# A change to a kernel

A Trainium2 kernel in raw Bass. Each change is traced through the code before it is run; then its result is given, and at the end why.

## The inputs

From the reference program:

~~~python
D_MODEL = 1024
BATCH = 1
SEQ = 512
DEPTH = 2
N_MIXERS = 2
N_META = 16
EXPAND = 2
E_POOL = EXPAND * D_MODEL
POOL_WINDOWS = (2, 4, 8, 16)
N_POOL_GROUPS = len(POOL_WINDOWS)
POOL_GROUP_DIM = E_POOL // N_POOL_GROUPS
E_HGRN = EXPAND * D_MODEL
HGRN_HEAD_DIM = 128
N_HGRN_HEADS = E_HGRN // HGRN_HEAD_DIM
CHUNK = 64
PAD_FRONT = (-N_META) % CHUNK
N_POOL_LAYERS = (DEPTH + 1) // 2
N_HGRN_LAYERS = DEPTH // 2
EPS = 1e-6
N_Q_HEADS = 8
N_KV_HEADS = 2
HEAD_DIM = 64
ATTN_WIDTH = N_Q_HEADS * HEAD_DIM
KV_WIDTH = N_KV_HEADS * HEAD_DIM
WINDOW = 128
ATTN_BLOCK = 128
GMLP_GROUPS = 4
GMLP_GROUP_DIM = 128
GMLP_WIDTH = GMLP_GROUPS * GMLP_GROUP_DIM
CHUNK_2 = 128
SPLITS = (ATTN_WIDTH, KV_WIDTH, KV_WIDTH, ATTN_WIDTH,
          GMLP_WIDTH, GMLP_WIDTH, GMLP_WIDTH, D_MODEL, D_MODEL)
IN_WIDTH = sum(SPLITS)
ALPHA = (2 * DEPTH) ** 0.25
BETA = (8 * DEPTH) ** -0.25
LN_EPS = 1e-5
_drawn_inputs = setup_inputs
def setup_inputs(seed=0):
    out = dict(first_inputs(seed))
    for name, value in second_inputs(seed + 1).items():
        if name != "x":
            out[name + "_2"] = value
    return out
def setup_inputs(seed=0):
    import zlib
    import numpy as np
    out = dict(_drawn_inputs(seed))
    spreads = {}
    factors = {'b_in_2': 8.0,
     'attn_sinks_2': 200.0,
     'gmlp_ln_g_2': 53.878,
     'gmlp_ln_b_2': 50.789,
     'w_spatial_2': 3.029,
     'b_spatial_2': 53.983,
     'b_out_2': 2.807,
     'w_branch_attn_2': 4.01}
    for name, (base, spread) in spreads.items():
        noise = np.random.default_rng([zlib.crc32(name.encode()), seed]).standard_normal(out[name].shape)
        drawn = base * np.exp(spread * noise) if base else spread * noise
        out[name] = __import__('jax').numpy.asarray(drawn.astype(out[name].dtype))
    for name, factor in factors.items():
        out[name] = (out[name] * factor).astype(out[name].dtype)
    return out
~~~

## The kernel

This version passes the check below. Parts that the changes do not touch are left out, as marked.

~~~python
from contextlib import ExitStack
import concourse.bass as bass
from concourse import mybir
F32 = mybir.dt.float32
F32R = mybir.dt.float32r
I32 = mybir.dt.int32
ALU = mybir.AluOpType
ACT = mybir.ActivationFunctionType
AX_X = mybir.AxisListType.X
P = 128
D = 1024
KT = D // P
META = 16
SEQ = 512
T = META + SEQ
TH = T // 2
NG = 4
GT = 4
E = 2048
NH = E // P
CH = SEQ // P
# ... lines 22 to 26 left out
HD = 64
# ... lines 28 to 30 left out
RAW = 2
PIECES = 4
AHEAD = 3
CREDIT = 2
COL2 = {"q": 0, "k": 4, "v": 5, "za": 6, "u": 10, "vg": 14, "zg": 18, "ga": 22, "gg": 30}
# ... lines 36 to 47 left out
def plan_c():
    units, m, u = [], 0, 0
    def add(stage, first, count, kind):
        nonlocal m, u
        for n in range(count):
            half = n % 2 if kind == "k4" else 0
# ... lines 54 to 56 left out
    for stage, count in (("q", 4), ("k", 1), ("v", 1), ("za", 4), ("u", 4)):
# ... lines 58 to 60 left out
    for half in range(2):
# ... lines 62 to 67 left out
A_PLAN = plan_a()
C_PLAN, C_PIECES, C_UNITS = plan_c()
A_ITERS, A_PIECES, A_UNITS = 2, 28, len(A_PLAN)
# ... lines 71 to 74 left out
PB, UB = PA + A_ITERS * A_PIECES, UA + A_ITERS * A_UNITS
B_PIECES, B_STEPS = 20, 24
PC, UC = PB + NG * B_PIECES, UB + NG * B_STEPS
def program(nc, a, out):
    with ExitStack() as ctx:
        def sb(name, shape, dt=F32, where=ctx):
            return where.enter_context(nc.sbuf_tensor(name, shape, dt))
        def sem(name):
            return ctx.enter_context(nc.semaphore(name))
# ... lines 84 to 90 left out
        whi = [sb(f"whi{s}", [P, 1024], F32R) for s in range(PIECES)]
# ... lines 92 to 102 left out
        with ExitStack() as in_a:
# ... lines 104 to 114 left out
            ga = sb("ga", [P, GT, T], where=in_a)
# ... lines 116 to 144 left out
        bvg = sb("bvg", [P, 512], where=in_c)
        gvg = sb("gvg", [P, 512], where=in_c)
        bevg = sb("bevg", [P, 512], where=in_c)
        bsp = sb("bsp", [P, 4, P], where=in_c)
        sinks = sb("sinks", [P, 8], where=in_c)
# ... lines 150 to 156 left out
        with ExitStack() as made_from:
# ... lines 158 to 160 left out
            zg = sb("zg", [P, 4, SEQ], where=made_from)
# ... lines 162 to 165 left out
        with ExitStack() as before_m:
            kf = sb("kf", [P, SEQ], where=before_m)
            kc = [sb(f"kc{n}", [P, 2, SEQ], where=before_m) for n in range(2)]
            vf = sb("vf", [P, SEQ], where=before_m)
            vtc = sb("vtc", [P, CH, P], where=before_m)
            vn = sb("vn", [P, CH, 512], where=before_m)
# ... lines 172 to 180 left out
        ws = gac[:, 0, :].rearrange("p (g s) -> p g s", g=4)
        raw_landed = [sem(f"raw_landed{s}") for s in range(RAW)]
        hi_ready, lo_ready, lin_done = sem("hi_ready"), sem("lo_ready"), sem("lin_done")
        acc_done = [sem(f"acc_done{s}") for s in range(2)]
# ... lines 185 to 200 left out
        sc_full, sc_done, q_step, k_step = sem("sc_full"), sem("sc_done"), sem("q_step"), sem("k_step")
        kt_full, kt_ready = sem("kt_full"), sem("kt_ready")
        kv_full, st_ready = sem("kv_full"), sem("st_ready")
        o_full, o2_ready, on_ready = sem("o_full"), sem("o2_ready"), sem("on_ready")
        ot_turned, hm_ready, hr_ready = sem("ot_turned"), sem("hm_ready"), sem("hr_ready")
# ... lines 206 to 212 stand in the diff
        apt_full, apt_ready, ao_full = sem("apt_full"), sem("apt_ready"), sem("ao_full")
        ya_ready, yahi_ready, yalo_ready = sem("ya_ready"), sem("yahi_ready"), sem("yalo_ready")
        vgb_ready, vgg_ready, vgn, vgr_ready = (sem("vgb_ready"), sem("vgg_ready"), sem("vgn"),
                                                sem("vgr_ready"))
        mix_full, yg_step = sem("mix_full"), sem("yg_step")
# ... lines 218 to 223 left out
        def wait_apart(eng, name, *waits):
            for s, v in waits:
                eng.wait_ge(s, v)
            eng.sem_inc(passed[name], 1)
        def raw_view(kind, m):
            slot, q = raw[(m // 2) % RAW], m % 2
            if kind == "vg":
                return slot[:, 1024 * q:1024 * (q + 1)].rearrange("p (k n) -> p k n", k=2)
            w = 128 if kind == "k8" else 256
            return slot[:, :].rearrange("p (k n) -> p k n", n=2 * w)[:, :, q * w:(q + 1) * w]
        def piece(bufs, kind, m):
            return bufs[m % PIECES][:, :].rearrange("p (k n) -> p k n", k={"k8": 8, "k4": 4, "vg": 2}[kind])
        def split_hi(act, kind, m, before, landed, freed):
            act.wait_ge(raw_landed[(m // 2) % RAW], landed)
            if freed is not None:
                act.wait_ge(lin_done, freed)
            act.activation(piece(whi, kind, m), raw_view(kind, m), ACT.Copy).then_inc(hi_ready, 1)
        def split_lo(dve, kind, m, before):
            dve.wait_ge(hi_ready, before + m + 1)
            dve.tensor_tensor(piece(wlo, kind, m), raw_view(kind, m), piece(whi, kind, m),
                              ALU.subtract).then_inc(lo_ready, 1)
        def landed_ab(before, m):
            return before * 4 + 16 * (m // 4 + 1)
        def products(pe, dst, stat, mov, first, last):
            pe.matmul(dst, stat[0], mov[0], start=first, stop=False)
            pe.matmul(dst, stat[0], mov[1], start=False, stop=False)
            return pe.matmul(dst, stat[1], mov[0], start=False, stop=last)
        def unit(pe, slot, kind, m, half, K, rhs, tokens, k_wait=None, mid=None):
            hi, lo = piece(whi, kind, m), piece(wlo, kind, m)
            cols = slice(128 * half, 128 * half + 128)
# ... lines 254 to 264 left out
            mm.then_inc(lin_done, 1)
# ... lines 266 to 282 left out
        def weighted_lo(dve, v, k, wcol):
            dve.wait_ge(xhi_ready, 8 * v + k + 1)
            dve.scalar_tensor_tensor(out=xlo[:, k, :], in0=h[:, k, :], scalar=vec1[:, wcol + k:wcol + k + 1],
                                     in1=xhi[:, k, :], op0=ALU.mult, op1=ALU.subtract).then_inc(xlo_ready, 1)
# ... lines 287 to 304 left out
        def inverse_vector(dve, v, src, dst, eps, tokens):
            dve.tensor_scalar(dst, src, eps, None, ALU.add).then_inc(ms_ready, 1)
# ... lines 307 to 326 left out
        def h_after_out(step0, unit0):
            return lambda eng, k: eng.wait_ge(acc_done[k % 2], unit0 // 2 + k // 2 + 1)
# ... lines 329 to 350 left out
        def b_tensor_step(pe, s, pair, par):
            for x in range(2):
# ... lines 353 to 360 left out
                elif s <= LEVELS + 1:
# ... lines 362 to 372 left out
                    for c in range(CH):
                        keys = kb[par][x][:, META + P * c:META + P * c + P]
                        q = qb[par][x][:, P * c:P * c + P]
                        if level == 0:
                            dst = small[:, P * c:P * c + P]
                        else:
                            q = second_halves(q, m)
                            dst = small[:, 64 * c:64 * c + 64].rearrange("p (b m) -> p b m", m=m)
# ... lines 381 to 412 left out
        def b_vector_step(dve, s, pair, par):
            if 1 <= s <= LEVELS + 1:
                level = s - 1
                for x in range(2):
                    dve.wait_ge(sc_full, 16 * pair + 2 * level + x + 1)
                    q = qb[par][x][:, :]
                    if level == 0:
                        dve.tensor_tensor(q, q, fb[par][x][:, META:T], ALU.mult).then_inc(q_step, 1)
# ... lines 421 to 434 left out
                    dst = ab[x][:, :, :].rearrange("p c (b two m) -> p c b two m", two=2, m=m)[:, :, :, 1, :]
# ... lines 436 to 438 left out
            elif s == LEVELS + 3:
                for x in range(2):
# ... lines 441 to 444 left out
                    for c in range(CH - 1):
                        dve.wait_ge(st_ready, 8 * pair + 4 * x + c + 1)
                        dve.scalar_tensor_tensor(out=st[x][:, c + 1, :], in0=st[x][:, c, :],
                                                 scalar=tb[x][128][:, c:c + 1],
                                                 in1=aux[:, x, P * (c + 1):P * (c + 2)],
                                                 op0=ALU.mult, op1=ALU.add).then_inc(st_ready, 1)
# ... lines 451 to 468 left out
        def b_scalar_step(act, s, pair, par):
# ... lines 470 to 481 left out
            elif s == LEVELS + 4:
# ... lines 483 to 497 left out
            elif s == LEVELS + 5:
# ... lines 499 to 510 left out
        def c_base(i):
            return UC + C_STEPS * i
        ATT = [(p, b) for p in range(4) for b in range(CH)]
        STEP_OF = {}
        FREED = {}
        n_steps = 0
        for entry in C_PLAN:
            stage, index, kind, m, half, u = entry
            if kind == "vg":
                for q in range(4):
                    FREED[m + q] = n_steps + q + 1
                n_steps += 4
            else:
                n_steps += 1
                FREED[m] = n_steps
            STEP_OF[stage, index] = n_steps
        C_KIND = {}
        for stage, index, kind, m, half, u in C_PLAN:
            for q in range(4 if kind == "vg" else 1):
                C_KIND[m + q] = kind
        def c_done(i, u):
            return UC // 2 + (C_UNITS // 2) * i + u // 2 + 1
        def c_slots():
            att = pv = 0
            order = []
            for entry in C_PLAN:
                stage, index, kind, m, half, u = entry
                for q in range(4 if kind == "vg" else 1):
                    side = []
                    if stage == "za" and index == 0:
                        side.append(("vtc", 0))
                        side.append(("ws", 0))
                    elif att < len(ATT) and stage in ("za", "u", "vg", "zg", "ga", "gg"):
                        side.append(("att", att))
                        att += 1
                    elif att < len(ATT) + 2 and att >= len(ATT):
                        side.append(("att", att))
                        att += 1
                    if stage in ("gg",) and index < 4:
                        side.append(("mix", index))
# ... lines 551 to 556 stand in the diff
            w = 256 if kind == "k8" else 512
            sp.dma_start(raw[slot][:, :].rearrange("p (k n) -> p k n", n=w), src)\
              .then_inc(raw_landed[slot], 16)
        w_in_a = a["pool_w_in"][0].rearrange("(k p) n -> p k n", p=P)
        w_grp = a["pool_w_grp"][0].rearrange("g (k p) n -> p (g k) n", p=P)
# ... lines 562 to 569 left out
        def _(sp):
            def const(dst, src):
                sp.dma_start(dst, src).then_inc(const_landed, 16)
# ... lines 573 to 578 left out
            const(rows2[BIN:BOUT, :], a["b_in_2"].rearrange("l (k p) -> (l k) p", p=P))
# ... lines 580 to 583 left out
            with sp.Fori(0, A_ITERS) as i:
                n = 0
                for gg in range(2):
                    g = 2 * i + gg
                    srcs = [("k8", w_in_a[:, :, bass.ds(512 * g + 256 * c, 256)]) for c in range(2)]
                    srcs += [("k8", w_in_a[:, :, bass.ds(E + 512 * g + 256 * c, 256)]) for c in range(2)]
                    srcs += [("k4", w_grp[:, bass.ds(GT * g, GT), :])]
                    srcs += [("k4", w_out_a[:, bass.ds(GT * g, GT), 512 * c:512 * c + 512]) for c in range(2)]
                    for kind, src in srcs:
                        load_chunk(sp, n, n % 2, src, kind, PA + A_PIECES * i + 2 * n - 2 + CREDIT)
                        n += 1
            def load_pair(i, part):
                pair, _, before = pair_units(i, part)
                for n, col in enumerate((E, 0, 2 * E, 3 * E)):
                    load_chunk(sp, n, n % 2, w_in_b[:, :, bass.ds(col + 256 * pair, 256)], "k8",
                               before + 2 * n - 2 + CREDIT)
            def load_out_b(g, before):
                for n in range(2):
                    load_chunk(sp, n, n % 2, w_out_b[:, bass.ds(GT * g, GT), 512 * n:512 * n + 512], "k4",
# ... lines 603 to 612 left out
            with sp.Fori(0, DEPTH) as i:
                before = PC + C_PIECES * i
                chunks = []
                for stage, index, kind, m, half, u in C_PLAN:
                    if half or m % 2:
                        continue
                    if kind == "vg":
                        for c in range(2):
                            chunks.append((kind, w_in_c[:, bass.ds(8 * i + 4 * c, 4),
                                                        P * COL2["vg"]:P * COL2["vg"] + 512]))
                    elif stage == "wo":
                        chunks.append((kind, w_out_c[:, bass.ds(8 * i, 8), P * index:P * index + 256]))
                    elif kind == "k4":
                        src = w_bra if stage == "bra" else w_brg
                        chunks.append((kind, src[:, bass.ds(4 * i, 4), P * index:P * index + 512]))
                    else:
                        col = P * (COL2[stage] + index)
                        chunks.append((kind, w_in_c[:, bass.ds(8 * i, 8), col:col + 256]))
                for n, (kind, src) in enumerate(chunks):
                    value = before + CREDIT if n < 2 else before + 2 * n - 2 + CREDIT
                    load_chunk(sp, n, n % 2, src, kind, value)
# ... lines 634 to 639 left out
        def _(pool):
# ... lines 641 to 646 left out
            with pool.Fori(0, NG) as i:
                for par in range(2):
                    pair = 2 * i + par
                    for level in range(1, LEVELS + 1):
                        for x in range(2):
# ... lines 652 to 658 left out
                            pool.tensor_tensor(first_halves(k, m), first_halves(k, m),
                                               both[:, :, 1].unsqueeze(2).to_broadcast([P, n, m]), ALU.mult)\
                                .then_inc(k_step, 1)
                            pool.tensor_tensor(tb[x][2 * m][:, 0:n], both[:, :, 0], both[:, :, 1], ALU.mult)\
                                .then_inc(k_step, 1)
            pool.wait_ge(xlo_ready, 24)
            pool.dma_start(nd[:, :], a["c_nd"]).then_inc(c_landed, 16)
# ... lines 666 to 691 stand in the diff
            pe.transpose(aux2[:, 0, 0:N_V1], rows1[:, :], ident[0:N_V1, 0:N_V1]).then_inc(vec_full, 1)
            pe.transpose(aux2[:, 1, 0:N_V2], rows2[:, :], ident[0:N_V2, 0:N_V2]).then_inc(vec_full, 1)
            pe.wait_ge(x_landed, 16 * (CH + 1))
            for k in range(KT):
                pe.wait_ge(acc_done[k % 2], k // 2)
                for c in range(CH):
                    pe.transpose(acc[k % 2][:, 0, P * c:P * c + P], xt[:, c, P * k:P * k + P], ident[:, :])
                pe.transpose(acc[k % 2][:, 1, 0:META], mt[:, P * k:P * k + P], ident[0:META, 0:META])\
                  .then_inc(lin_done, 1)
# ... lines 701 to 705 left out
            with pe.Fori(0, A_ITERS) as i:
                for u, (gg, stage, n, kind, m, half) in enumerate(A_PLAN):
                    G = 2 * i + gg
                    pe.wait_ge(acc_done[u % 2], UA // 2 + (A_UNITS // 2) * i + u // 2)
# ... lines 710 to 713 left out
                    elif stage == "out":
# ... lines 715 to 718 left out
                    unit(pe, u % 2, kind, m, half, KT if kind == "k8" else GT, rhs, T, k_wait)
            def b_pair(i, part, process):
# ... lines 721 to 727 left out
                for j, (what, x) in enumerate(PAIR_UNITS):
                    pe.wait_ge(acc_done[x], pair_half(part, i) + j // 2)
# ... lines 730 to 735 left out
            def b_out(g, u0h, p0):
                z = lambda k, t0, w: (zhib[:, k, :], zlob[:, k, :])
                for n in range(OUT_UNITS):
                    pe.wait_ge(acc_done[n % 2], u0h + n // 2)
                    pe.wait_ge(lo_ready, p0 + n // 2 + 1 + CREDIT)
                    unit(pe, n % 2, "k4", n // 2, n % 2, GT, z, SEQ,
# ... lines 742 to 753 left out
            def att_tensor(i, s):
                base = 16 * i
                if s < len(ATT):
                    p, b = ATT[s]
                    if s == 0:
                        pe.wait_ge(kd_landed, 64 * i + 64)
                        pe.wait_ge(kz_ready, 4 * i + 4)
# ... lines 761 to 763 left out
                    pe.matmul(aux[:, 0, :].rearrange("p (x k) -> p x k", x=2)[:, :, lo:],
                              qc[:, p, P * b:P * b + P], kc[p // 2][:, :, P * (b - 1) + lo:P * (b + 1)],
# ... lines 766 to 775 left out
                if 2 <= s:
# ... lines 777 to 780 left out
                    for x in range(2):
                        kv = (2 * p + x) // 4
                        for kb_ in range(0 if b else 1, 2):
                            mm = pe.matmul(aux2[HD * x:HD * x + HD, 1, P * b:P * b + P],
                                           vtc[:, b - 1 + kb_, HD * kv:HD * kv + HD],
# ... lines 786 to 788 left out
            def side_tensor(i, what, n):
                if what == "vtc":
                    pe.wait_ge(acc_done[1], c_done(i, 5))
# ... lines 792 to 794 left out
                elif what == "ws":
                    pe.wait_ge(lc_landed, 96 * i + 96)
                    for g in range(4):
                        mm = pe.transpose(aux2[:, 1, P * g:P * g + P], ws[:, g, :], ident[:, :])
                    mm.then_inc(ws_full, 1)
                elif what == "att":
                    if n == 0:
# ... lines 802 to 809 stand in the diff
                    mm.then_inc(mix_full, 1)
            def mean_part(i, k):
                pe.wait_ge(wo_ready, 8 * i + k + 1)
                pe.matmul(aux[:, 1, :], ones_d[:, :], h[:, k, META:T], start=(k == 0),
                          stop=(k == KT - 1)).then_inc(mean_used, 1)
            with pe.Fori(0, DEPTH) as i:
                for (stage, index, kind, m, half, u), q, side in C_ORDER:
                    if q == 0:
                        pe.wait_ge(acc_done[u % 2], c_done(i, u) - 1)
                    pe.wait_ge(lo_ready, PC + C_PIECES * i + m + q + 1 + CREDIT)
                    if stage == "vg":
                        if q == 0:
                            pe.wait_ge(acc_done[1], c_done(i, u + 1) - 1)
                        hi, lo = piece(whi, kind, m + q), piece(wlo, kind, m + q)
# ... lines 824 to 829 left out
                        mm.then_inc(lin_done, 1)
                    else:
# ... lines 832 to 837 left out
                        elif stage == "wo":
# ... lines 839 to 845 left out
                        unit(pe, u % 2, kind, m, half, GT if kind == "k4" else KT, rhs, SEQ, k_wait)
# ... lines 847 to 863 left out
        def _(act):
# ... lines 865 to 871 left out
            for k in range(KT):
                act.wait_ge(acc_done[k % 2], k // 2 + 1)
# ... lines 874 to 876 left out
            for m in range(AHEAD):
                split_hi(act, "k8", m, PA, 16 * (m // 4 + 1), None)
            def a_split(i, m):
                m += AHEAD
                kinds = (["k8"] * 8 + ["k4"] * 6) * 2 + ["k8"] * AHEAD
                freed = [max(n + 1 for n, e in enumerate(A_PLAN) if e[4] == f) for f in range(A_PIECES)]
# ... lines 883 to 888 left out
            with act.Fori(0, A_ITERS) as i:
                for u, (gg, stage, n, kind, m, half) in enumerate(A_PLAN):
                    G, slot = 2 * i + gg, u % 2
                    if stage != "out":
                        act.wait_ge(lin_done, UA + A_UNITS * i + u + 1)
                    if stage == "gate":
                        act.wait_ge(acc_done[slot], UA // 2 + (A_UNITS // 2) * i + u // 2 + 1)
                        if n >= 2:
                            act.wait_ge(ga_ready, 4 * G + n - 1)
                        act.activation(sga[slot][:, :], ga[:, n, :], ACT.Sigmoid).then_inc(siga_ready, 1)
                    last_of_piece = kind == "k8" or half == 1
# ... lines 900 to 903 left out
                    if stage == "grp":
                        act.wait_ge(acc_done[slot], UA // 2 + (A_UNITS // 2) * i + u // 2 + 1)
                        act.activation(zhia[:, n, :], pz[slot][:, :], ACT.Copy).then_inc(zahi_ready, 1)
            for k in range(KT):
                act.wait_ge(acc_done[k % 2], UB // 2 - 4 + k // 2 + 1)
# ... lines 909 to 912 left out
            B_KINDS = ["k8"] * 16 + ["k4"] * 4
            def b_split(p0, m, kind, freed):
                split_hi(act, kind, m % 4, None, 4 * p0 + 16 * (m // 4 + 1), freed)
            def b_pair(i, part, process, after):
# ... lines 917 to 924 left out
                for j, (what, x) in enumerate(PAIR_UNITS):
                    side()
                    if what != "i":
                        act.wait_ge(acc_done[x], pair_half(part, i) + j // 2 + 1)
# ... lines 929 to 934 left out
                    elif what == "q":
                        act.wait_ge(f_ready, 2 * pair + x + 1)
                        act.activation(sgb[x][:, 0:SEQ], qb[par][x][:, :], ACT.Sigmoid).then_inc(sgb_ready, 1)
                    elif what == "g":
                        act.wait_ge(qg_ready, 2 + 4 * pair + x + 1)
                        act.activation(sgb[x][:, 0:SEQ], gb[par][x][:, :], ACT.Sigmoid).then_inc(sgb_ready, 1)
                    m = j + AHEAD
                    b_split(p0, m, "k8" if m < 8 else after, u0 + m - 3)
                    side()
            def b_out_splits(u0, p0, ahead):
                for n in range(1, OUT_UNITS, 2):
                    m = n // 2 + AHEAD
                    if m < 4 or ahead:
                        act.wait_ge(lin_done, u0 + n + 1)
                        freed = u0 if m == 3 else u0 + 2 * (m - 3)
                        b_split(p0, m, "k4" if m < 4 else "k8", freed)
            b_pair(None, "first", None, "k8")
            with act.Fori(0, NG - 1) as i:
                b_pair(i, "odd", (2 * i, 0), "k8")
                b_pair(i, "even", (2 * i + 1, 1), "k4")
                b_out_splits(UB + 24 + B_STEPS * i, PB + 24 + B_PIECES * i, True)
            b_pair(NG - 1, "odd", (2 * (NG - 1), 0), "k4")
            for s in range(STEPS):
# ... lines 958 to 967 stand in the diff
                    p, b = ATT[s]
                    lo, z = (0 if b else P), s % 2
                    act.wait_ge(arow, 4 * (base + s) + 4)
                    for x in range(2):
# ... lines 972 to 983 left out
                if s >= 2 and ATT[s - 2][1] == CH - 1:
                    p = ATT[s - 2][0]
                    act.wait_ge(ya_ready, 1 + 4 * i + p + 1)
                    act.activation(yah[:, p, :], sq[p % 2][:, 0:SEQ], ACT.Copy).then_inc(yahi_ready, 1)
# ... lines 988 to 995 stand in the diff
                    b = bias(COL2[stage] + index) if stage in COL2 else None
                    step = STEP_OF[stage, index] - (3 - q if stage == "vg" else 0)
                    if stage not in ("bra", "brg"):
                        act.wait_ge(lin_done, c_base(i) + step)
                    if stage == "q":
                        act.activation(qc[:, n, :], psum, ACT.Identity, scale=ATT_SCALE,
                                       bias=qbias[:, bass.ds(4 * i + n, 1)]).then_inc(acc_done[slot], 1)
# ... lines 1003 to 1019 stand in the diff
                        act.activation((gac if stage == "ga" else ggc)[:, n, :], psum, ACT.Sigmoid, bias=b)\
                           .then_inc(acc_done[slot], 1)
                    elif stage == "wo":
                        if index >= 2:
                            act.wait_ge(wo_ready, 8 * i + index - 1)
                        act.activation(xn[slot][:, 0:SEQ], psum, ACT.Identity,
                                       bias=vec2[:, bass.ds(BOUT + 8 * i + index, 1)])\
                           .then_inc(acc_done[slot], 1)
# ... lines 1028 to 1038 stand in the diff
                        elif what == "vtc":
                            act.wait_ge(vtc_full, i + 1)
                            act.activation(vtc[:, :, :], aux2[:, 0, :].rearrange("p (c d) -> p c d", c=CH),
                                           ACT.Copy).then_inc(vtc_ready, 1)
                        elif what == "mix":
# ... lines 1044 to 1050 stand in the diff
                        act.activation(mhi[:, index, :], gac[:, n, :], ACT.Copy).then_inc(mhi_ready, 1)
                for k in range(KT):
                    act.wait_ge(xc_ready, 8 * i + k + 1)
                    if k >= 2:
                        act.wait_ge(sq_used, 24 + 8 * i + k - 1)
# ... lines 1056 to 1068 left out
        def _(dve):
            for counted in (zb_ready, asc_ready, ya_ready, yg_step, k_ready, win_step,
# ... lines 1071 to 1078 left out
            for l in range(DEPTH):
                dve.tensor_scalar(qbias[:, 4 * l:4 * l + 4], vec2[:, NIN2 * l:NIN2 * l + 4], ATT_SCALE, None,
                                  ALU.mult).then_inc(vec_ready, 1)
# ... lines 1082 to 1087 left out
            dve.tensor_tensor(lbt[:, 5, :], lbt[:, 3, :], lbt[:, 4, :], ALU.add).then_inc(lb_step, 1)
# ... lines 1089 to 1091 left out
            dve.tensor_tensor(lbt[:, 0, :], lbt[:, 3, :], lbt[:, 6, :], ALU.mult).then_inc(lb_step, 1)
            dve.tensor_tensor(lbt[:, 1, :], lbt[:, 4, :], lbt[:, 6, :], ALU.mult).then_inc(lb_step, 1)
            dve.wait_ge(lb_step, 7)
            dve.tensor_tensor(lbt[:, 2, :], lbt[:, 0, :], lbt[:, 1, :], ALU.add).then_inc(lb_step, 1)
# ... lines 1096 to 1098 left out
            dve.tensor_scalar(oml[:, :], lb[:, :], -1.0, 1.0, ALU.mult, ALU.add).then_inc(lb_step, 1)
            for k in range(KT):
                dve.wait_ge(lin_done, k + 1)
                dve.tensor_copy(h[:, k, META:T], acc[k % 2][:, 0, :])
                dve.tensor_copy(h[:, k, 0:META], acc[k % 2][:, 1, 0:META]).then_inc(acc_done[k % 2], 1)
# ... lines 1104 to 1107 left out
            for m in range(AHEAD):
                split_lo(dve, "k8", m, PA)
# ... lines 1110 to 1113 left out
            def silu_a(G, n):
                dve.wait_ge(siga_ready, 4 * G + n + 1)
                dve.tensor_tensor(ga[:, n, :], ga[:, n, :], sga[n % 2][:, :], ALU.mult).then_inc(ga_ready, 1)
            A_KINDS = (["k8"] * 8 + ["k4"] * 6) * 2 + ["k8"] * AHEAD
            with dve.Fori(0, A_ITERS) as i:
                for u, (gg, stage, n, kind, m, half) in enumerate(A_PLAN):
                    G, slot = 2 * i + gg, u % 2
                    done = UA // 2 + (A_UNITS // 2) * i + u // 2 + 1
                    if stage != "out":
                        dve.wait_ge(lin_done, UA + A_UNITS * i + u + 1)
                    if stage == "v":
                        v, w0 = vpad[slot], 24 * G + 6 * n
                        if n == 0:
                            dve.wait_ge(pads_ready, 4)
                        dve.wait_ge(win_step, 1 + w0 - 6 * min(n, 1))
                        dve.tensor_tensor(halves(v[:, META:META + T]), acc_all(slot), halves(rstd[:, :]),
                                          ALU.mult).then_inc(acc_done[slot], 1)
                        dve.wait_ge(acc_done[slot], done)
# ... lines 1132 to 1135 left out
                        if n:
                            dve.wait_ge(win_step, 1 + w0)
                        dve.tensor_tensor(shifted(spad[0], 0), shifted(v, 1), shifted(v, 0), ALU.add)\
                           .then_inc(win_step, 1)
                        for j, by in enumerate((2, 4, 8)):
                            dve.wait_ge(win_step, 1 + w0 + j + 1)
                            src, dst = spad[j % 2], spad[1 - j % 2]
# ... lines 1143 to 1145 left out
                        dve.wait_ge(win_step, 1 + w0 + 4)
                        dve.tensor_tensor(spad[1][:, META:2 * META], spad[1][:, META:2 * META],
                                          pool_c[:, bass.ds(G, 1), 4:20].rearrange("p g c -> p (g c)"),
                                          ALU.mult).then_inc(win_step, 1)
                        dve.wait_ge(win_step, 1 + w0 + 5)
# ... lines 1151 to 1155 left out
                    elif stage == "gate":
                        dve.tensor_tensor(halves(ga[:, n, :]), acc_all(slot), halves(rstd[:, :]),
                                          ALU.mult).then_inc(acc_done[slot], 1)
                        if n:
                            silu_a(G, n - 1)
                    elif stage == "grp":
# ... lines 1162 to 1166 left out
                        dve.scalar_tensor_tensor(out=halves(pz[slot][:, :]), in0=acc_all(slot),
                                                 scalar=vec1[:, bass.ds(PSC + GT * G + n, 1)],
                                                 in1=halves(ga[:, n, :]), op0=ALU.mult, op1=ALU.mult)\
                           .then_inc(acc_done[slot], 1)
                    else:
                        dve.wait_ge(lin_done, UA + A_UNITS * i + u + 1)
                        dve.tensor_tensor(halves(h[:, n, :]), acc_all(slot), halves(h[:, n, :]), ALU.add)\
                           .then_inc(acc_done[slot], 1)
# ... lines 1175 to 1185 left out
            def b_pair(i, part, process, after):
# ... lines 1187 to 1194 left out
                def finish(j):
                    what, x = PAIR_UNITS[j]
                    col = bass.ds(2 * pair + x, 1)
                    if what == "f":
                        dve.wait_ge(sgb_ready, 6 * pair + x + 1)
                        dve.tensor_scalar(fb[par][x][:, :], sgb[x][:, :], oml[:, col], lb[:, col],
                                          ALU.mult, ALU.add).then_inc(f_ready, 1)
# ... lines 1202 to 1204 left out
                    elif what in "qg":
                        dve.wait_ge(sgb_ready, 6 * pair + (3 if what == "q" else 5) + x)
                        dst = (qb if what == "q" else gb)[par][x]
                        dve.tensor_tensor(dst[:, :], dst[:, :], sgb[x][:, 0:SEQ], ALU.mult)\
                           .then_inc(qg_ready, 1)
                for j, (what, x) in enumerate(PAIR_UNITS):
                    side()
                    dve.wait_ge(lin_done, u0 + j + 1)
                    if what in "fi":
                        dst = (snb if what == "f" else ib[par])[x]
                        if what == "f":
                            dve.wait_ge(k_ready, 1 + 2 * pair)
                        dve.tensor_tensor(halves(dst[:, :]), acc_all(x), halves(rstd[:, :]), ALU.mult)\
                           .then_inc(acc_done[x], 1)
                    else:
                        dst = (qb if what == "q" else gb)[par][x]
                        dve.tensor_tensor(dst[:, :], acc[x][:, 0, :], rstd[:, META:T], ALU.mult)\
                           .then_inc(acc_done[x], 1)
# ... lines 1223 to 1228 left out
            def split_lo_at(p0, m, kind):
                dve.wait_ge(hi_ready, p0 + m + 1)
                dve.tensor_tensor(piece(wlo, kind, m), raw_view(kind, m), piece(whi, kind, m),
                                  ALU.subtract).then_inc(lo_ready, 1)
            def b_out(u0, p0, ahead):
                for n in range(OUT_UNITS):
                    dve.wait_ge(lin_done, u0 + n + 1)
                    dve.tensor_tensor(h[:, n, META:T], acc[n % 2][:, 0, :], h[:, n, META:T], ALU.add)\
                       .then_inc(acc_done[n % 2], 1)
                    m = n // 2 + AHEAD
                    if n % 2 and (m < 4 or ahead):
                        split_lo_at(p0, m, "k4" if m < 4 else "k8")
# ... lines 1241 to 1243 left out
            with dve.Fori(0, NG - 1) as i:
                b_pair(i, "odd", (2 * i, 0), "k8")
                b_pair(i, "even", (2 * i + 1, 1), "k4")
                b_out(UB + 24 + B_STEPS * i, PB + 24 + B_PIECES * i, True)
            b_pair(NG - 1, "odd", (2 * (NG - 1), 0), "k4")
# ... lines 1249 to 1252 left out
            def att_vector(i, s):
                base = 16 * i
                if s < len(ATT):
# ... lines 1256 to 1258 left out
                    for x in range(2):
                        dve.scalar_tensor_tensor(out=sc[z][:, x, lo:], in0=nd[:, lo:], scalar=SLOPES[2 * p + x],
                                                 in1=aux[:, 0, 2 * P * x + lo:2 * P * (x + 1)],
                                                 op0=ALU.mult, op1=ALU.add).then_inc(asc_ready, 1)
# ... lines 1263 to 1265 left out
                    sink = sinks[:, 2 * p:2 * p + 2]
                    dve.tensor_tensor(sm[z][:, 1, :], sm[z][:, 0, :], sink, ALU.max).then_inc(arow, 1)
                    dve.wait_ge(arow, 4 * (base + s) + 2)
                    dve.tensor_scalar(sm[z][:, 2, :], sm[z][:, 1, :], -1.0, None, ALU.mult).then_inc(arow, 1)
                    dve.tensor_tensor(sm[z][:, 3, :], sink, sm[z][:, 1, :], ALU.subtract).then_inc(arow, 1)
            def att_vector_norm(i, s):
                base = 16 * i
                if s < len(ATT):
# ... lines 1274 to 1276 left out
                    dve.tensor_tensor(sm[z][:, 6, :], sm[z][:, 4, :], sm[z][:, 5, :], ALU.add).then_inc(aprob, 1)
# ... lines 1278 to 1280 left out
                    for x in range(2):
                        dve.tensor_scalar(pr[z][:, x, lo:], pr[z][:, x, lo:], sm[z][:, 7, x:x + 1], None,
                                          ALU.mult).then_inc(aprob, 1)
                if s >= 2 and ATT[s - 2][1] == CH - 1:
                    p = ATT[s - 2][0]
                    dve.wait_ge(ao_full, base + s - 1)
                    dve.tensor_tensor(sq[p % 2][:, 0:SEQ], aux2[:, 1, :], za[:, p, :], ALU.mult)\
# ... lines 1288 to 1291 left out
            def mix_vector(i, g):
                y, w0 = xn[g % 2][:, 0:SEQ], 12 * i + 3 * g
                dve.wait_ge(mix_full, 4 * i + g + 1)
                dve.tensor_tensor(y.rearrange("p (c t) -> p c t", c=CH),
                                  aux[:, 1, :].rearrange("p (c t) -> p c t", c=CH),
                                  bsp[:, g:g + 1, :].to_broadcast([P, CH, P]), ALU.add).then_inc(yg_step, 1)
                dve.wait_ge(yg_step, 1 + w0 + 1)
                dve.tensor_tensor(y, y, ug[:, g, :], ALU.mult).then_inc(yg_step, 1)
                dve.wait_ge(yg_step, 1 + w0 + 2)
                dve.tensor_tensor(y, y, zg[:, g, :], ALU.mult).then_inc(yg_step, 1)
# ... lines 1302 to 1308 stand in the diff
                for c in range(CH):
                    wait_apart(dve, "dve", (vgn, w0 + 4 + c))
                    dve.bn_aggr(vgst[:, c, 6:8], vgst[:, c, 0:6]).then_inc(vgn, 1)
                dve.wait_ge(vgn, w0 + 8)
# ... lines 1313 to 1329 stand in the diff
                    c_split(i, m)
                for (stage, index, kind, m, half, u), q, side in C_ORDER:
                    slot, n = u % 2, index % 4
                    psum = acc[slot][:, 0, :]
                    step = c_base(i) + STEP_OF[stage, index]
                    if stage in ("za", "zg"):
                        dve.wait_ge(sigc_ready, 8 * i + (4 if stage == "zg" else 0) + n + 1)
                        dve.scalar_tensor_tensor(out=(za if stage == "za" else zg)[:, n, :], in0=psum,
                                                 scalar=vec2[:, bass.ds(NIN2 * i + COL2[stage] + n, 1)],
                                                 in1=sgc[slot][:, :], op0=ALU.add, op1=ALU.mult)\
                           .then_inc(acc_done[slot], 1)
                    elif stage == "vg" and q == 3:
                        dve.wait_ge(lin_done, step)
                        dve.wait_ge(lc_landed, 96 * i + 96)
                        for c in range(CH):
                            dve.tensor_tensor(vn[:, c, :], acc[c // 2][:, c % 2, :], bvg[:, :], ALU.add)\
                               .then_inc(acc_done[c // 2] if c % 2 else vgb_ready, 1)
                    elif stage == "bra":
                        dve.wait_ge(lin_done, step)
                        dve.tensor_tensor(gac[:, n, :], psum, gac[:, n, :], ALU.mult).then_inc(acc_done[slot], 1)
                    elif stage == "brg":
                        dve.wait_ge(lin_done, step)
                        dve.tensor_tensor(ggc[:, n, :], psum, ggc[:, n, :], ALU.mult).then_inc(acc_done[slot], 1)
                        dve.wait_ge(acc_done[slot], c_done(i, u))
                        dve.tensor_tensor(gac[:, n, :], gac[:, n, :], ggc[:, n, :], ALU.add)\
                           .then_inc(m_ready, 1)
                    elif stage == "wo":
                        dve.wait_ge(acc_done[slot], c_done(i, u))
                        dve.scalar_tensor_tensor(out=h[:, index, META:T], in0=h[:, index, META:T],
                                                 scalar=ALPHA, in1=xn[slot][:, 0:SEQ], op0=ALU.mult,
                                                 op1=ALU.add).then_inc(wo_ready, 1)
# ... lines 1361 to 1363 left out
                    if (kind != "k4" or half == 1) and m + q + AHEAD < C_PIECES:
                        c_split(i, m + q + AHEAD)
                    for what, s in side:
                        if what == "att":
                            att_vector_norm(i, s)
                        elif what == "ws":
                            dve.wait_ge(ws_full, i + 1)
                            dve.tensor_tensor(wst[:, :, :], aux2[:, 1, :].rearrange("p (g t) -> p g t", g=4),
                                              causal[:, None, :].to_broadcast([P, 4, P]), ALU.mult)\
# ... lines 1373 to 1380 stand in the diff
                           .then_inc(mlo_ready, 1)
                dve.wait_ge(mean_used, 8 * i + 8)
                for k in range(KT):
                    dve.tensor_tensor(h[:, k, META:T], h[:, k, META:T], aux[:, 1, :], ALU.subtract)\
# ... lines 1385 to 1387 left out
                def scaled(k):
                    dve.tensor_tensor(h[:, k, META:T], h[:, k, META:T], rstd[:, 0:SEQ], ALU.mult)\
                       .then_inc(ln_t, 1)
                    dve.wait_ge(ln_t, 8 * i + k + 1)
                    dve.tensor_scalar(h[:, k, META:T], h[:, k, META:T], vec2[:, bass.ds(LNG + 8 * i + k, 1)],
                                      vec2[:, bass.ds(LNB + 8 * i + k, 1)], ALU.mult, ALU.add)\
# ... lines 1394 to 1401 left out
_INS = ["x", "meta_tokens", "norm_w", "pool_w_in", "pool_w_grp", "pool_scale", "pool_w_out", "hgrn_w_in",
        "hgrn_lb_logits", "hgrn_o_norm", "hgrn_w_out", "final_norm_w", "w_in_2", "b_in_2", "attn_sinks_2",
        "gmlp_ln_g_2", "gmlp_ln_b_2", "w_spatial_2", "b_spatial_2", "w_branch_attn_2", "w_branch_gmlp_2",
# ... lines 1405 to 1437 left out
~~~

## The check

Each version is built for the chip and then run in the instruction-level simulator with its race detector on. The run must end, and the outputs must be finite and agree with the reference within bounds. A version can fail by a data race, a semaphore race, a deadlock, NaN or inf, wrong values, a read of memory that it has not written, or a refusal by the build. The simulator fills memory that was never written with NaN and refuses most reads of bytes that still belong to an earlier tile. The race detector takes semaphore waits and drains, with what follows from them, as order. Queue order serves between TensorE's matmuls and transposes, except in the row-tile case below; on another engine it does not order a compute instruction's write after an earlier compute instruction's read, whatever the distance. It also counts as data races, when nothing orders them, two engines on one PSUM bank and 32-partition quadrant, reads included; two matmuls from different row tiles of one tiling mode into one bank and quadrant; and two Pool instructions in which different Q7 cores both read or both write the same 16 partitions, the cores being counted from each operand's start partition. A wait on an engine's compute instruction covers its earlier compute instructions. Most reads of SBUF or PSUM bytes last written under another tensor's name are refused, padding included.

## Change 1, to the kernel above

~~~diff
--- before.py
+++ after.py
@@ -206,7 +206,7 @@
         zb_ready, zbhi_ready, zblo_ready = sem("zb_ready"), sem("zbhi_ready"), sem("zblo_ready")
         lc_landed, ws_full, ws_ready = sem("lc_landed"), sem("ws_full"), sem("ws_ready")
         sigc_ready, kd_landed = sem("sigc_ready"), sem("kd_landed")
-        kz_ready = sem("kz_ready")
+        kz_ready, vn_step = sem("kz_ready"), sem("vn_step")
         vtc_full, vtc_ready = sem("vtc_full"), sem("vtc_ready")
         asc_full, asc_ready, arow = sem("asc_full"), sem("asc_ready"), sem("arow")
         aexp, aprob = sem("aexp"), sem("aprob")
@@ -551,6 +551,7 @@
                     order.append((entry, q, side))
             return order
         C_ORDER = c_slots()
+        GA_PIECES = next(e[3] for e in C_PLAN if e[0] == "ga") + AHEAD - 1
         block = ctx.enter_context(nc.Block())
         def load_chunk(sp, n, slot, src, kind, value):
             wait_apart(sp, "sp", (lo_ready, value))
@@ -666,26 +667,19 @@
             pool.dma_start(causal[:, :], a["c_causal"]).then_inc(c_landed, 16)
             with pool.Fori(0, DEPTH) as i:
                 wait_apart(pool, "pool", (lin_done, c_base(i)))
-                def rows(dst, src):
-                    pool.dma_start(dst, src).then_inc(lc_landed, 16)
-                def row(name, w):
-                    return a[name][bass.ds(i, 1), :].to_broadcast([P, w])
-                rows(ws, a["w_spatial_2"].rearrange("l g t s -> t (l g) s")[:, bass.ds(4 * i, 4), :])
-                rows(bvg[:, :], a["b_in_2"][bass.ds(i, 1), P * COL2["vg"]:P * COL2["vg"] + 512]
-                     .to_broadcast([P, 512]))
-                rows(gvg[:, :], row("gmlp_ln_g_2", 512))
-                rows(bevg[:, :], row("gmlp_ln_b_2", 512))
-                rows(bsp[:, :, :].rearrange("p g t -> p (g t)"),
-                     a["b_spatial_2"].rearrange("l g t -> l (g t)")[bass.ds(i, 1), :].to_broadcast([P, 512]))
-                rows(sinks[:, :], row("attn_sinks_2", 8))
                 for kv in range(2):
                     for x in range(2):
                         pool.memset(kc[kv][HD * x:HD * x + HD, 1 - x, :], 0.0).then_inc(kz_ready, 1)
-                wait_apart(pool, "pool", (acc_done[0], c_done(i, 4)))
-                for kv in range(2):
-                    for x in range(2):
-                        pool.dma_start(kc[kv][HD * x:HD * x + HD, x, :], kf[HD * kv:HD * kv + HD, :])\
-                            .then_inc(kd_landed, 16)
+                pool.wait_ge(kz_ready, 4 * i + 4)
+                for m in range(C_PIECES):
+                    split_lo(pool, C_KIND[m], m, PC + C_PIECES * i)
+                    if GA_PIECES <= m < GA_PIECES + CH:
+                        c = m - GA_PIECES
+                        v = vn[:, c, :]
+                        pool.wait_ge(vgn, 14 * i + 11 + c)
+                        pool.tensor_tensor(v, v, gvg[:, :], ALU.mult).then_inc(vn_step, 1)
+                        pool.wait_ge(vn_step, 8 * i + 2 * c + 1)
+                        pool.tensor_tensor(v, v, bevg[:, :], ALU.add).then_inc(vn_step, 1)
         @block.tensor
         def _(pe):
             pe.wait_ge(const_landed, 16 * 11)
@@ -802,8 +796,8 @@
                         pe.wait_ge(vtc_ready, i + 1)
                     att_tensor(i, n)
                 else:
-                    pe.wait_ge(vgn, 22 * i + 22)
-                    pe.wait_ge(yg_step, 1 + 12 * i + 3 * n)
+                    pe.wait_ge(vn_step, 8 * i + 8)
+                    pe.wait_ge(yg_step, 1 + 12 * i + max(3 * n - 2, 0))
                     for c in range(CH):
                         mm = pe.matmul(aux[:, 1, P * c:P * c + P], vn[:, c, P * n:P * n + P], wst[:, n, :],
                                        start=True, stop=True)
@@ -958,10 +952,6 @@
                 b_scalar_step(act, s, 2 * NG - 1, 1)
             b_out_splits(UB + 16 + B_STEPS * (NG - 1), PB + 16 + B_PIECES * (NG - 1), False)
             norm_scalar(act, 2, SEQ, lambda e, k: e.wait_ge(acc_done[k % 2], UC // 2 - 4 + k // 2 + 1))
-            def c_split(i, m):
-                landed = 4 * PC + 16 * (m // 4 + 1) + (16 * 14 if (m // 2) % 2 == 0 else 16 * 13) * i
-                freed = c_base(i) + (FREED[m - PIECES] if m >= PIECES else 0)
-                split_hi(act, C_KIND[m], m, None, landed, freed)
             def att_scalar(i, s):
                 base = 16 * i
                 if s < len(ATT):
@@ -988,8 +978,19 @@
             with act.Fori(0, DEPTH) as i:
                 def bias(col):
                     return vec2[:, bass.ds(NIN2 * i + col, 1)]
-                for m in range(AHEAD):
-                    c_split(i, m)
+                act.wait_ge(lin_done, c_base(i))
+                def rows(dst, src):
+                    act.dma_start(dst, src).then_inc(lc_landed, 16)
+                def row(name, w):
+                    return a[name][bass.ds(i, 1), :].to_broadcast([P, w])
+                rows(ws, a["w_spatial_2"].rearrange("l g t s -> t (l g) s")[:, bass.ds(4 * i, 4), :])
+                rows(bvg[:, :], a["b_in_2"][bass.ds(i, 1), P * COL2["vg"]:P * COL2["vg"] + 512]
+                     .to_broadcast([P, 512]))
+                rows(gvg[:, :], row("gmlp_ln_g_2", 512))
+                rows(bevg[:, :], row("gmlp_ln_b_2", 512))
+                rows(bsp[:, :, :].rearrange("p g t -> p (g t)"),
+                     a["b_spatial_2"].rearrange("l g t -> l (g t)")[bass.ds(i, 1), :].to_broadcast([P, 512]))
+                rows(sinks[:, :], row("attn_sinks_2", 8))
                 for (stage, index, kind, m, half, u), q, side in C_ORDER:
                     slot, n = u % 2, index % 4
                     psum = acc[slot][:, 0, :]
@@ -1003,17 +1004,16 @@
                     elif stage in ("k", "v"):
                         act.activation((kf if stage == "k" else vf)[:, :], psum, ACT.Identity, bias=b)\
                            .then_inc(acc_done[slot], 1)
+                        if stage == "k":
+                            act.wait_ge(acc_done[slot], c_done(i, u))
+                            for kv in range(2):
+                                for x in range(2):
+                                    act.dma_start(kc[kv][HD * x:HD * x + HD, x, :],
+                                                  kf[HD * kv:HD * kv + HD, :]).then_inc(kd_landed, 16)
                     elif stage in ("za", "zg"):
                         act.activation(sgc[slot][:, :], psum, ACT.Sigmoid, bias=b).then_inc(sigc_ready, 1)
                     elif stage == "u":
                         act.activation(ug[:, n, :], psum, ACT.Gelu, bias=b).then_inc(acc_done[slot], 1)
-                    elif stage == "vg" and q == 3:
-                        for c in range(CH):
-                            if c % 2 == 0:
-                                act.wait_ge(vgb_ready, 2 * i + c // 2 + 1)
-                            else:
-                                act.wait_ge(acc_done[c // 2], c_done(i, u + c // 2))
-                            act.activation(vn[:, c, :], vn[:, c, :], ACT.Gelu).then_inc(vgg_ready, 1)
                     elif stage in ("ga", "gg"):
                         if index == 4:
                             act.wait_ge(mlo_ready, 8 * i + 4)
@@ -1028,11 +1028,6 @@
                     for what, s in side:
                         if what == "att":
                             att_scalar(i, s)
-                    if kind != "k4" or half == 1:
-                        if m + q + AHEAD < C_PIECES:
-                            if kind == "k4":
-                                act.wait_ge(lin_done, c_base(i) + step)
-                            c_split(i, m + q + AHEAD)
                     for what, s in side:
                         if what == "att":
                             att_scalar_turned(i, s)
@@ -1044,7 +1039,14 @@
                             act.wait_ge(yg_step, 1 + 12 * i + 3 * s + 3)
                             act.activation(ygh[:, s, :], xn[s % 2][:, 0:SEQ], ACT.Copy).then_inc(yghi_ready, 1)
                     if stage == "vg" and q == 3:
-                        act.wait_ge(vgn, 22 * i + 10)
+                        for c in range(CH):
+                            if c % 2 == 0:
+                                act.wait_ge(vgb_ready, 2 * i + c // 2 + 1)
+                            else:
+                                act.wait_ge(acc_done[c // 2], c_done(i, u + c // 2))
+                            act.activation(vn[:, c, :], vn[:, c, :], ACT.Gelu).then_inc(vgg_ready, 1)
+                    if stage == "zg" and n == 0:
+                        act.wait_ge(vgn, 14 * i + 10)
                         act.activation(vgr[:, :], vgr[:, :], ACT.Sqrt).then_inc(vgr_ready, 1)
                     if stage == "brg":
                         act.wait_ge(m_ready, 8 * i + index + 1)
@@ -1302,7 +1304,7 @@
                 dve.wait_ge(yghi_ready, 4 * i + g + 1)
                 dve.tensor_tensor(ygl[:, g, :], y, ygh[:, g, :], ALU.subtract).then_inc(yglo_ready, 1)
             def vg_norm(i):
-                w0 = 22 * i
+                w0 = 14 * i
                 for c in range(CH):
                     dve.wait_ge(vgg_ready, 4 * i + c + 1)
                     dve.bn_stats(vgst[:, c, 0:6], vn[:, c, :]).then_inc(vgn, 1)
@@ -1313,17 +1315,17 @@
                 dve.tensor_scalar(vgr[:, :], vgst[:, :, 7], LN_EPS, None, ALU.add).then_inc(vgn, 1)
                 dve.wait_ge(vgn, w0 + 9)
                 dve.reciprocal(vgr[:, :], vgr[:, :]).then_inc(vgn, 1)
+            def vg_scale(i):
                 dve.wait_ge(vgr_ready, i + 1)
                 for c in range(CH):
                     v = vn[:, c, :]
                     dve.tensor_scalar(v, v, vgst[:, c, 6:7], vgr[:, c:c + 1], ALU.subtract, ALU.mult)\
                        .then_inc(vgn, 1)
-                    dve.wait_ge(vgn, w0 + 11 + 3 * c)
-                    dve.tensor_tensor(v, v, gvg[:, :], ALU.mult).then_inc(vgn, 1)
-                    dve.wait_ge(vgn, w0 + 12 + 3 * c)
-                    dve.tensor_tensor(v, v, bevg[:, :], ALU.add).then_inc(vgn, 1)
             def c_split(i, m):
-                split_lo(dve, C_KIND[m], m, PC + C_PIECES * i)
+                landed = 4 * PC + 16 * (m // 4 + 1) + (16 * 14 if (m // 2) % 2 == 0 else 16 * 13) * i
+                dve.wait_ge(raw_landed[(m // 2) % RAW], landed)
+                dve.wait_ge(lin_done, c_base(i) + (FREED[m - PIECES] if m >= PIECES else 0))
+                dve.tensor_copy(piece(whi, C_KIND[m], m), raw_view(C_KIND[m], m)).then_inc(hi_ready, 1)
             dve.wait_ge(c_landed, 32)
             with dve.Fori(0, DEPTH) as i:
                 for m in range(AHEAD):
@@ -1373,8 +1375,10 @@
                                .then_inc(ws_ready, 1)
                         elif what == "mix":
                             mix_vector(i, s)
-                    if stage == "vg" and q == 3:
+                    if stage == "zg" and n == 0:
                         vg_norm(i)
+                    if stage == "zg" and n == 1:
+                        vg_scale(i)
                     if stage == "brg":
                         dve.wait_ge(mhi_ready, 8 * i + index + 1)
                         dve.tensor_tensor(mlo[:, index, :], gac[:, n, :], mhi[:, index, :], ALU.subtract)\
~~~

### Trace

1. Diff, in order.
 - New semaphore `vn_step`; new constant `GA_PIECES`, the m of the first ga piece + 2.
 - Pool: six row DMAs and four kc DMAs leave. In come `kz_ready` wait, `split_lo` for all pieces (raw, whi, wlo, `lo_ready`), and the gvg/bevg operations on vn.
 - PE mix: waits `vn_step` 8i+8 and `yg_step` 1+12i+max(3n-2,0).
 - ACT: `c_split` leaves; row DMAs enter at loop top, kc DMAs after k; gelu moves behind the attention side of vg q 3; Sqrt moves to zg 0.
 - DVE: `vg_norm` splits in two, `vgn` goes from 22 to 14 per layer, `c_split` now makes whi by `tensor_copy`.

2. Pool operands. raw, whi, wlo, vn, gvg and bevg are all SBUF tensors, so the PSUM ban does not apply. Do different Q7 cores meet on one range? The memsets start at partition 0 or 64 on kc, while every later Pool operand starts at 0 and none is kc. `pool.wait_ge(kz_ready, 4 * i + 4)` stands between as well. No overlap.

3. The split chain. Is a whi buffer overwritten too early? Piece m=4 at i=0: DVE waits `raw_landed[0]` at 4*PC+32, then `lin_done` c_base(0)+FREED[0] = c_base(0)+1, then copies into whi[0]. Pool waits `hi_ready` PC+5 and writes wlo[0]. PE's read of piece 0 precedes that `lin_done`, and Pool's read of whi[0] for piece 0 precedes PE's through `lo_ready`. For m=0..2 the wait is c_base(i), the end of all earlier products. The wlo write inherits the DVE order through `hi_ready`. Closed by the `lin_done` wait.

4. Raw slots. SP waits `lo_ready` before+2n-2+2 for chunk n from n=1 on. For n=2 that is pieces 0 and 1 subtracted by Pool, which itself followed DVE's copy of them. Both readers are finished, so the next DMA and its `raw_landed` increment come after DVE's wait. The landed formula moved unchanged.

5. Changed incrementers. `hi_ready` was raised by ACT in B and is raised by DVE in C; can the two mix? DVE's first C increment waits for `lin_done` c_base(0), and PE's products waited for `lo_ready`, which followed every ACT increment. `lo_ready` passes from DVE to Pool: Pool waits PC+1 on `hi_ready`, an increment of DVE issued after its B splits. Ordered in both cases.

6. Deadlock through `c_split` on DVE. At piece m, DVE splits m+3 and waits for FREED[m-1]. PE's unit m-1 needs accumulators released at earlier entries, already passed by DVE. At a vg trip q=0 the value is that of u 3; at q=1..3 it is the previous q's `n_steps+q`. For k4, the split waits for half 1 and FREED holds the last user, so the removed ACT `lin_done` wait is not needed by the split. ACT's other work at brg waits for `m_ready`, which follows DVE's product. The bodies of the k4 plan lines are left out. No cycle is visible.

7. Pool against DVE. First ga piece is G. Pool finishes lo(G+2) and waits `vgn` 14i+11. DVE made hi(G+2) at entry G-1, zg 3, while `vg_scale` ran at zg 1. The value is already certain to arrive without help from later Pool work. The last vn trip is c=3 at piece G+5; mix 0 belongs to gg 0, piece G+8, whose `lo_ready` already comes behind it.

8. `vgn` counts at i=0: stats 1..4, aggregates 5..8, add 9, reciprocal 10, scales 11..14. ACT waits 10, Pool 11+c. At i=1, w0=14 and the waits are 24 and 25+c. vgr is rewritten at layer 1 after `vgn` 22, which includes layer 0's scale reads. Counts agree.

9. `vn_step`: c=0 raises 1 after the multiply, Pool waits 8i+1, then 2; c=3 waits 7 and ends at 8. PE waits 8i+8. DVE writes vn in layer 1 only behind PE's layer 0 products, which waited for 8. The Trainium skill's GPSIMD page warns that successive Pool instructions are no barrier; here a semaphore wait stands between the pair.

10. ACT and DVE around zg. ACT's gelu needs `vgb_ready` and `acc_done` from DVE's bias adds at vg q 3, which need only `lin_done` and `lc_landed`. DVE's `vg_norm` at zg 0 needs `vgg_ready`, raised by ACT one entry earlier. ACT's Sqrt wait comes after its zg 0 sigmoid and attention work, so DVE can reach reciprocal 10. DVE's `vg_scale` at zg 1 needs `vgr_ready`, already issued by ACT. No circle.

11. Mix bank. `aux[:, 1, :]` is read only by the first of three `yg_step` operations. For n=1 PE waits 1+12i+1, for n=3 it waits 1+12i+7 = groups 0 and 1 plus the first of group 2. n=0 keeps 1+12i. The later two operations touch y, ug and zg, not aux. The weaker number is still exact.

12. Row DMAs from ACT. Do they overwrite layer 0 data still in use? gvg and bevg readers are Pool, then `vn_step`, then PE; bsp and sinks pass through yg and attention to products; gac passes through mhi and mlo to wo. All precede `lin_done` c_base(1). At i=0 the wait value equals Pool's old one, though Pool had also `xlo_ready` 24; ACT has its own third norm ahead and the rows touch none of h, xhi, xlo. Pool's first read of gvg follows `vgn` 11, behind DVE's `lc_landed` 96i+96 wait. Six DMAs of 16 give 96. No cast or accumulation occurs, so by the Trainium skill's DMA page the ACT queue may issue them.

13. kc DMAs. ACT waits `acc_done[0]` at c_done(i, 4), its own completed kf write, then issues four. They write `[x]` halves while the memsets write `1 - x`. PE waits `kd_landed` 64i+64 and `kz_ready` 4i+4. kf is rewritten in layer 1 behind products that needed those DMAs. These two ACT waits lack the `wait_apart` form used on SP and Pool; nothing printed makes the plain form wrong.

14. Numbers. The hi value is still a copy into F32R, and the lo value still subtracts that stored hi, so the pair sums as before; the Pool multiply and add are fp32 elementwise.

15. Forecast: every moved producer keeps a chain to its readers. The riskiest new access is Pool writing wlo while PE may still read it; DVE's `lin_done` wait followed by Pool's `hi_ready` wait closes it. Remaining doubt is in the left-out lines and the plain waits before ACT's DMAs. A pass is expected.

Verdict before the run: it passes the check (chance of passing: 80 in 100).

### Result

The version passed the check.

## Why change 1 passed

A near version failed with a data race:

~~~text
RaceCondition: Serialization hazard (Pool instruction with Q7 core 0 writing SBUF partitions 64-79 then Pool instruction with Q7 core 4 writing SBUF partitions 64-79): the earlier instruction is Pool instruction #245 and engine Pool is only synchronized with Pool instructions through #239 when the current instruction issues; two Q7 cores both reading, or both writing, the same 16 SBUF partitions at the same time can corrupt data and hang the Pool engine (seen on trn2 hardware). Make the Pool engine wait for the earlier instruction's completion before it issues the current one.
Earlier instruction:
[cut]
~~~

From that version to this one:

~~~diff
--- before.py
+++ after.py
@@ -671,4 +671,5 @@
                     for x in range(2):
                         pool.memset(kc[kv][HD * x:HD * x + HD, 1 - x, :], 0.0).then_inc(kz_ready, 1)
+                pool.wait_ge(kz_ready, 4 * i + 4)
                 for m in range(C_PIECES):
                     split_lo(pool, C_KIND[m], m, PC + C_PIECES * i)
~~~

The risk lies where Pool's memsets meet its new splits. `pool.memset(kc[kv][HD * x:HD * x + HD, 1 - x, :], 0.0)` with x=1 starts at partition 64, so core 0 writes partitions 64-79. The first `split_lo(pool, ...)` writes wlo from partition 0, so core 4 writes 64-79. The tensors differ, but the checker's rule, given in the message, counts partitions. The first `split_lo` waits on `hi_ready`, which DVE raises before it has waited on anything that follows these memsets, and so covers none of them.

`pool.wait_ge(kz_ready, 4 * i + 4)` closes this: four memsets per layer raise `kz_ready` by four. The near version lacks only that line. Its message names core 0 writing 64-79, then core 4 writing 64-79, with Pool synchronized through #239 while the earlier instruction is #245. The pair is likely a memset with x=1 and the first split.

On the next trip the order is reversed, splits before memsets. There `wait_apart(pool, "pool", (lin_done, c_base(i)))` serves, because PE's products waited for `lo_ready` from Pool's splits. The vn operations are ordered by `vn_step`, which PE's mix awaits at 8i+8 before later products.

On a chip. No chip run of this version is shown, and a pass in the simulator leaves that open.

The trace in hindsight. The forecast was right. Step 2 decided it by quoting the `kz_ready` wait, but its conclusion "No overlap" is false; "none is kc" is true but beside the point, since the rule counts partitions and not tensors. Cores 0 and 4 both write partitions 64-79, in different tensors; the wait alone protects them.

Step 7 is false in "mix 0 belongs to gg 0, piece G+8". `index == 4` waits for `mlo_ready` 8i+4, which needs brg 3, so gg 0 comes before ga 4, likely at G+4 (plan body left out). Its `lo_ready` does not cover the c=3 trip after G+5; PE's wait `vn_step` 8i+8 does. DVE makes hi(G+5) at entry G+2, before mix 0, so nothing blocks.

Steps 6 and 7 rest on left-out plan lines. The pass settles, for the checker, step 13's doubt over ACT's plain waits.

To carry over. When work moves onto Pool behind an operand that starts at partition 64, count the Q7 cores from each operand's start across different tensors too, and look for a Pool wait that covers the earlier instruction, on its own semaphore or through another engine's chain, at the loop's back edge as well.
